# A change to a kernel

A Trainium2 kernel in raw Bass. Each change is traced through the code before it is run; then its result is given, and at the end why.

## The inputs

From the reference program:

~~~python
D_MODEL = 1024
BATCH = 1
SEQ = 256
DEPTH = 2
GRID_W = 64
CTX_LEN = 256
N_HEADS = 8
N_KV_HEADS = 2
HEAD_DIM = 64
GROUP = N_HEADS // N_KV_HEADS
WINDOW = 128
BLOCK = 128
ROPE_BASE = 10000.0
ROPE_FREQS = HEAD_DIM // 4
CONF_W = 256
CONF_K = 31
SC_W = 256
SC_K = 3
FN_W = 256
FN_GROUPS = 4
FN_GROUP_W = FN_W // FN_GROUPS
N_BRANCH = 4
Q_W = N_HEADS * HEAD_DIM
KV_W = N_KV_HEADS * HEAD_DIM
IN_SIZES = (Q_W, KV_W, KV_W, 2 * CONF_W, SC_W, SC_W, SC_W, FN_W, N_BRANCH * D_MODEL)
IN_W = Q_W + 2 * KV_W + 2 * CONF_W + 3 * SC_W + FN_W + N_BRANCH * D_MODEL
D_FF = 2816
FFN_K = 3
EPS = 1e-6
NEG_INF = -1e30
kernel_name = "hybrid_parallel_mixer_dit_block"
_drawn_inputs = setup_inputs
def setup_inputs(seed: int = 0) -> dict:
    key = jax.random.key(seed)
    ks = jax.random.split(key, 25)
    D = D_MODEL
    def nrm(k, shape, s):
        return jax.random.normal(k, shape, jnp.float32) * s
    return {
        "x": nrm(ks[0], (BATCH, SEQ, D), 1.0),
        "c": nrm(ks[1], (BATCH, D), 1.0),
        "ctx": nrm(ks[2], (BATCH, CTX_LEN, D), 1.0),
        "c_ctx": nrm(ks[3], (D,), 1.0),
        "w_ada": nrm(ks[4], (DEPTH, D, 6 * D), 0.5 * D ** -0.5),
        "b_ada": nrm(ks[5], (DEPTH, 6 * D), 0.02),
        "g_mix": 1.0 + nrm(ks[6], (DEPTH, D), 0.02),
        "w_in": nrm(ks[7], (DEPTH, D, IN_W), D ** -0.5),
        "attn_sink": nrm(ks[8], (DEPTH, N_HEADS), 1.0),
        "conf_dw_w": nrm(ks[9], (DEPTH, CONF_K, CONF_W), CONF_K ** -0.5),
        "conf_dw_b": nrm(ks[10], (DEPTH, CONF_W), 0.02),
        "conf_ln_g": 1.0 + nrm(ks[11], (DEPTH, CONF_W), 0.02),
        "conf_ln_b": nrm(ks[12], (DEPTH, CONF_W), 0.02),
        "sc_w": nrm(ks[13], (DEPTH, SC_K, SC_W), SC_K ** -0.5),
        "w_br_attn": nrm(ks[14], (DEPTH, Q_W, D), Q_W ** -0.5),
        "w_br_conf": nrm(ks[15], (DEPTH, CONF_W, D), CONF_W ** -0.5),
        "w_br_sconv": nrm(ks[16], (DEPTH, SC_W, D), SC_W ** -0.5),
        "w_br_fourier": nrm(ks[17], (DEPTH, FN_W, D), FN_W ** -0.5),
        "w_out": nrm(ks[18], (DEPTH, D, D), D ** -0.5),
        "g_ffn": 1.0 + nrm(ks[19], (DEPTH, D), 0.02),
        "w_up": nrm(ks[20], (DEPTH, D, 2 * D_FF), D ** -0.5),
        "ffn_dw_w": nrm(ks[21], (DEPTH, FFN_K, D_FF), FFN_K ** -0.5),
        "ffn_dw_b": nrm(ks[22], (DEPTH, D_FF), 0.02),
        "w_down": nrm(ks[23], (DEPTH, D_FF, D), D_FF ** -0.5),
        "g_final": 1.0 + nrm(ks[24], (D,), 0.02),
    }
def setup_inputs(seed=0):
    import zlib
    import numpy as np
    out = dict(_drawn_inputs(seed))
    spreads = {}
    factors = {'ctx': 3.307,
     'g_mix': 4.827,
     'attn_sink': 8.0,
     'conf_dw_b': 64.0,
     'conf_ln_g': 200.0,
     'conf_ln_b': 200.0,
     'g_ffn': 20.199,
     'ffn_dw_b': 29.533,
     'g_final': 23.077}
    for name, (base, spread) in spreads.items():
        noise = np.random.default_rng([zlib.crc32(name.encode()), seed]).standard_normal(out[name].shape)
        drawn = base * np.exp(spread * noise) if base else spread * noise
        out[name] = __import__('jax').numpy.asarray(drawn.astype(out[name].dtype))
    for name, factor in factors.items():
        out[name] = (out[name] * factor).astype(out[name].dtype)
    return out
~~~

## The kernel

This version passes the check below. Parts that the changes do not touch are left out, as marked.

~~~python
from contextlib import ExitStack
import concourse.bass as bass
from concourse import mybir
F32 = mybir.dt.float32
F32R = mybir.dt.float32r
BF16 = mybir.dt.bfloat16
ALU = mybir.AluOpType
ACT = mybir.ActivationFunctionType
AX = mybir.AxisListType
P = 128
D = 1024
DEPTH = 2
SEQ = 256
CTX = 256
KD = D // P
N_HEADS = 8
HEAD = 64
Q_W, KV_W = 512, 128
CONF_W, CONF_K = 256, 31
SC_W, SC_K = 256, 3
FN_W = 256
D_FF = 2816
HALF_FF = D_FF // 2 // P
EPS = 1e-6
NT = SEQ + CTX
# ... lines 26 to 31 stand in the diff
ADA_L = ADA_A + ADA_B
PHASES = [("in", 18, 8), ("fn", 8, 10), ("sc", 8, 10), ("at", 12, 8), ("cf", 8, 10), ("out", 8, 8),
          ("up0", 22, 8), ("dn0", 8, HALF_FF), ("up1", 22, 8), ("dn1", 8, HALF_FF)]
START, SIZE, LEN = {}, [], {}
for _name, _count, _tiles in PHASES:
    START[_name] = len(SIZE)
    LEN[_name] = _count
    SIZE += [_tiles] * _count
PER_LAYER = len(SIZE)
# ... lines 41 to 54 left out
FILLS = []
# ... lines 56 to 59 left out
PLACE = {_f: _p for _p, _f in enumerate(FILLS)}
# ... lines 61 to 80 left out
    _at += _n
NMAT = _at
SQUARED = {1: 0, 2: 8, 3: 16, 4: 23}
SUMMED = {1: 0, 2: 7, 3: 14, 4: 20}
# ... lines 85 to 90 stand in the diff
        self.slot = n % SLOTS
    def up(self, base, per=4):
        return base if self.i is None else base + per * self.i
    def filled(self, item, ahead=0):
        p = PLACE[(item, self.n + ahead)]
        per = 0 if self.i is None else (PLACE[(item, self.n + ahead + SLOTS)] - p) * 16 // SLOTS
        return p % SLOTS, self.up(16 * (p // SLOTS + 1), per)
def walk(eng, layer, name, step, lead=0, skip=0, keep=0):
    first, count = layer * PER_LAYER + START[name], LEN[name]
    if lead:
        skip = max(skip, -(-lead // SLOTS))
    groups = (count - keep) // SLOTS
    if groups - skip < 2:
        skip = groups = 0
    for idx in range(lead, min(skip * SLOTS, count)):
        step(Step(first + idx, idx))
    if groups:
        with eng.Fori(skip, groups) as i:
            for j in range(SLOTS):
                step(Step(first + j, j, i))
        lead = 0
    for idx in range(max(lead, groups * SLOTS), count):
        step(Step(first + idx, idx))
def program(nc, io):
    ctx = ExitStack()
    with ctx:
        base = -(-nc.sbuf_base // 32) * 32
        top = [base]
        def at(name, shape, dt, offset):
            return nc.alloc_sbuf_tensor_at(name, [P] + shape, dt, offset=offset)
        def place(name, shape, dt=F32):
            size = 4
            for s in shape:
                size *= s
            offset = top[0]
            top[0] += -(-size // 32) * 32
            return at(name, shape, dt, offset)
        SLOT = HALF_FF * P
        raw = place("raw", [SLOTS, SLOT])
        w_hi = place("w_hi", [SLOTS, SLOT], F32R)
        w_lo = place("w_lo", [SLOTS, SLOT], F32R)
        sum_off = top[0]
        ada_sum = place("ada_sum", [2, KD * P])
        X = place("X", [KD, NT])
        h_off = top[0]
        h_hi = place("h_hi", [KD, NT], F32R)
        h_lo = place("h_lo", [KD, NT], F32R)
# ... lines 138 to 143 left out
        q_off = top[0]
# ... lines 145 to 149 left out
        t_off = top[0]
        prob2 = place("prob", [2, NT])
        probT = place("probT", [2, NT])
        sqb = place("sqb", [NT])
# ... lines 154 to 158 left out
        mod = place("mod", [2, ADA_L, 2])
        gsc = place("gsc", [2, 2, KD])
        nsink = place("nsink", [DEPTH * N_HEADS])
        small = place("small", [2, 6, 2])
        band = at("band", [3, P], BF16, top[0])
# ... lines 164 to 169 stand in the diff
        mg_lo = at("mg_lo", [KD, NT], F32R, y_off + 4 * KD * NT)
        assert y_off + 4 * NT * 2 * HALF_FF <= t_off
# ... lines 172 to 177 stand in the diff
        cx = at("cx", [2, 2, SEQ + 2], F32, y_off + 4 * 18 * NT)
# ... lines 179 to 184 stand in the diff
        x_g = at("x_g", [KD, SEQ], F32, h_off)
        y_out = at("y_out", [2, D], F32, h_off + 4 * KD * NT)
        psA = [ctx.enter_context(nc.psum_tensor(f"psA{b}", [P, 512], F32)) for b in range(4)]
        psB = [ctx.enter_context(nc.psum_tensor(f"psB{b}", [P, 512], F32)) for b in range(4)]
        def reduce_bank(n):
            if n < START["fn"]:
                return psB[0]
            return psB[n % 2 + (2 if START["cf"] <= n < START["out"] else 0)]
# ... lines 193 to 198 stand in the diff
        def mix_bank(layer, n):
            return psB[1] if layer and n % 2 else psB[3]
        def turn_bank(layer, half):
            return psB[0 if layer else half]
# ... lines 203 to 206 left out
        def sem(name):
            return ctx.enter_context(nc.semaphore(name))
        raw_full = [sem(f"raw_full{s}") for s in range(SLOTS)]
        first_in = [sem(f"first_in{c}") for c in range(KD)]
        first_mm, first_row, first_turn, first_mod, wide_zero = map(sem, (
# ... lines 212 to 221 stand in the diff
        folded, v_mm, v_done, spread, sq_last, half_done, x_half = map(sem, (
            "folded", "v_mm", "v_done", "spread", "sq_last", "half_done", "x_half"))
        tap_pool = sem("tap_pool")
        csil_done, nsink_done, mod_done, gsc_done = map(sem, ("csil_done", "nsink_done", "mod_done", "gsc_done"))
        sq_done, sq_sum, stat, root, inv, ht, h_head, h_rest = map(sem, (
            "sq_done", "sq_sum", "stat", "root", "inv", "ht", "h_head", "h_rest"))
        pads, rot, rope, fc_mm, fc, fn_mm, fn_head, fn_rest = map(sem, (
            "pads", "rot", "rope", "fc_mm", "fc", "fn_mm", "fn_head", "fn_rest"))
        sc_step, sc_head, sc_rest, sigd = map(sem, ("sc_step", "sc_head", "sc_rest", "sigd"))
        s_mm, negm, expd, den, pn, t_mm, pt, o_mm, o_head, o_rest = map(sem, (
            "s_mm", "negm", "expd", "den", "pn", "t_mm", "pt", "o_mm", "o_head", "o_rest"))
        tap, ln_mean, ln_xc, ln_sq, ln_var, ln_root, ln_inv, ln_n, ln_silu, ln_head, ln_rest = map(sem, (
            "tap", "ln_mean", "ln_xc", "ln_sq", "ln_var", "ln_root", "ln_inv", "ln_n", "ln_silu", "ln_head",
            "ln_rest"))
        m_sum, m_head, m_rest = map(sem, ("m_sum", "m_head", "m_rest"))
        cv, silu, hid_head, hid_rest, fin = map(sem, ("cv", "silu", "hid_head", "hid_rest", "fin"))
        fin_act, x_scaled, x_scaled_last, rows = map(sem, ("fin_act", "x_scaled", "x_scaled_last", "rows"))
# ... lines 239 to 277 left out
        block = ctx.enter_context(nc.Block())
        @block.sync
        def _(sp):
            sp.dma_start(vec[:, :], io["vec"]).then_inc(vecs_in, 16)
# ... lines 282 to 289 stand in the diff
                p = PLACE[("ada", a)]
                slot_free(p)
                sp.dma_start(raw[:, p % SLOTS, 0:KD * P], io["w_ada"][a]).then_inc(raw_full[p % SLOTS], 16)
            for j in range(4):
                sp.dma_start(X[:, 2 * j:2 * j + 2, :], io["x"][:, 2 * j:2 * j + 2, :]).then_inc(x_full[j], 16)
            sp.dma_start(mat[:, 0:MAT["rot"]], io["mat"][:, 0:MAT["rot"]]).then_inc(mats_in, 16)
            for c in range(KD):
                for n in ([0, 1], [2], [3])[c] if c < 3 else []:
                    sp.dma_start(raw[:, n, 0:KD * P], io["w_in0"][n]).then_inc(raw_full[n], 16)
                if c >= FIRST_SLOTS:
                    sp.wait_ge(first_mm, c - FIRST_SLOTS + 1)
                sp.dma_start(ada_first[:, c % FIRST_SLOTS, :, :].rearrange("p k n -> p (k n)"), io["w_first"][c])\
                    .then_inc(first_in[c], 16)
            sp.dma_start(mat[:, MAT["rot"]:NMAT], io["mat"][:, MAT["rot"]:NMAT]).then_inc(mats_late, 16)
            sp.dma_start(acc[:, 0, 0:2 * P], io["band"]).then_inc(band_in, 16)
            for layer in range(DEPTH):
                for name, _, tiles in PHASES:
                    src = io[f"w_{name}{layer}"]
                    def load(st):
# ... lines 309 to 313 left out
                        if st.i is None:
                            sp.dma_start(dst, src[st.idx]).then_inc(raw_full[p % SLOTS], 16)
                            if st.n - AHEAD in ADA_AT:
                                load_ada(ADA_AT[st.n - AHEAD])
# ... lines 318 to 324 stand in the diff
                        sp.wait_ge(tap_pool, POOL_STEPS)
                        sp.wait_ge(o_mm, NB[0])
                        sp.wait_ge(evac, START["at"] + LEN["at"])
                        sp.dma_start(x_in[:, :, :], io["x"]).then_inc(x_again, 16)
            for piece in range(4):
                side, t = divmod(piece, 2)
                sp.wait_ge((fin, fin_act)[t], side + 1)
                sp.dma_start(io["out"][t, :, 512 * side:512 * side + 512], y_out[:, t, 512 * side:512 * side + 512])\
                    .then_inc(stored, 16)
            sp.wait_ge(stored, 16 * 4)
        @block.gpsimd
        def _(pool):
# ... lines 337 to 340 left out
            for layer in range(DEPTH):
                if layer:
                    pool.wait_ge(chunk_done, PER_LAYER)
# ... lines 344 to 347 left out
                n0 = layer * PER_LAYER
# ... lines 349 to 370 left out
                for j in range(CONF_K):
# ... lines 372 to 378 left out
                    pool.tensor_scalar(part, src, w, 0.0, ALU.mult, ALU.add).then_inc(tap_pool, 1)
                    pool.wait_ge(tap_pool, c0 + 2 * j + 1)
                    pool.tensor_tensor(dst, dst, part, ALU.add).then_inc(tap_pool, 1)
                def add(n, idx, o, src):
                    pool.wait_ge(evac, n + idx + 1)
                    dst = branch_sum(layer, o)
                    pool.tensor_tensor(dst, dst, src[:, 0:T], ALU.add).then_inc(m_sum, 1)
# ... lines 386 to 392 left out
                for f in range(2):
                    p0 = HALF_FF * (2 * layer + f)
                    def hidden_rest(st):
                        if st.idx % 2:
                            pair, b = st.idx // 2, (st.idx // 2) % 2
                            pool.wait_ge(hid_head, st.up(p0 + pair + 1, 2))
                            dst = hid_lo[:, bass.ds(st.up(pair, 2), 1), 0:T].rearrange("p a t -> p (a t)")
# ... lines 400 to 405 stand in the diff
                pool.tensor_scalar(x_g[:, kk, :], X[:, kk, 0:SEQ], V("g_final", kk), 0.0, ALU.mult, ALU.add)\
                    .then_inc(x_scaled, 1)
        @block.tensor
        def _(pe):
            def product(out, st, tile, hi, lo, first, last):
                w0 = w_hi[:, st.slot, tile * P:(tile + 1) * P]
                w1 = w_lo[:, st.slot, tile * P:(tile + 1) * P]
                pe.matmul(out, w0, hi, start=first, stop=False)
# ... lines 414 to 421 stand in the diff
                    mm = product(out, st, kk, h_hi[:, kk, 0:T], h_lo[:, kk, 0:T], kk == 0, kk == KD - 1)
                return mm
            def first_product(c):
                pe.wait_ge(first_in[c], 16)
# ... lines 426 to 449 left out
            def reduce_in_front(st):
                if st.i is None and st.n in REDUCE:
                    pe.wait_ge(evac, st.n - SLOTS + 1)
                    reduce_group(REDUCE[st.n], reduce_bank(st.n))
# ... lines 454 to 459 stand in the diff
                for st in sts:
                    begin(st)
                splits = [slice(0, T)] if r is None else [slice(SEQ * s, SEQ * (s + 1)) for s in range(T // SEQ)]
                for s, cols in enumerate(splits):
                    for kk in range(count):
                        if r is not None and s == 0 and norm_streams(r) > 1:
                            if kk == 2:
                                mean_square(r, 1)
                            if kk == 5:
                                spread_inverse(r, 1)
                        pe.wait_ge(ready[0], ready[1] + count * s + kk + 1)
                        for st in sts:
                            mm = product(psA[st.slot][:, cols], st, kk, hi[:, kk, cols], lo[:, kk, cols],
                                         kk == 0, kk == count - 1)
                            if kk == count - 1 and s == len(splits) - 1:
                                mm.then_inc(chunk_done, 1)
# ... lines 476 to 493 left out
            def mean_square(r, s):
                if s:
                    pe.wait_ge(root, normed(r, 0))
                for last, squares in enumerate((sqa, sqb)):
                    if last:
                        pe.wait_ge(sq_last, normed(r, s) - 2)
                    else:
                        pe.wait_ge(sq_sum, SUMMED[r] + 6 + s)
                    for b in range(2 * s, 2 * s + 2):
                        mm = pe.matmul(psB[0][:, b:b + 1], squares[:, b * P:(b + 1) * P], M("mean")[:, 0:1],
                                       start=(not last and b == 2 * s), stop=bool(last), skip_group_check=True)
                mm.then_inc(stat, 1)
            def spread_inverse(r, s):
                pe.wait_ge(inv, normed(r, s))
                for b in range(2 * s, 2 * s + 2):
                    mm = pe.matmul(spread_bank[s][:, b * P:(b + 1) * P], root_col[:, b:b + 1].to_broadcast([P, P]),
                                   M("ident"), start=True, stop=True)
                mm.then_inc(spread, 1)
            def norm_stat(r):
                mean_square(r, 0)
                spread_inverse(r, 0)
# ... lines 515 to 543 left out
            for layer in range(DEPTH):
                n0 = layer * PER_LAYER
# ... lines 546 to 569 left out
                for idx in range(AHEAD if layer else FIRST_LEAD, LEN["in"]):
# ... lines 571 to 576 left out
                    cols = NT if both_streams else T
# ... lines 578 to 731 left out
                def project(st):
# ... lines 733 to 738 left out
                    for kk in range(KD):
                        mm = product(psA[st.slot][:, 0:T], st, kk, mg_hi[:, kk, 0:T], mg_lo[:, kk, 0:T],
                                     kk == 0, kk == KD - 1)
                    mm.then_inc(chunk_done, 1)
# ... lines 743 to 761 stand in the diff
                        if st.idx >= KD - 2 and T == NT and f == 1:
                            if st.idx == KD - 1:
                                last_pair(st, hid_hi, hid_lo, HALF_FF, 2)
                            return
# ... lines 766 to 770 left out
                        mm.then_inc(chunk_done, 1)
# ... lines 772 to 803 left out
        def _(act):
            def head(st, tiles):
                if st.i is None and st.n + AHEAD >= TOTAL:
                    return
                r, full = st.filled("w", AHEAD)
                act.wait_ge(raw_full[r], full)
                if st.n >= 1:
                    act.wait_ge(chunk_done, st.up(st.n))
                s = (st.n + AHEAD) % SLOTS
                act.activation(w_hi[:, s, 0:tiles * P], raw[:, r, 0:tiles * P], ACT.Copy).then_inc(head_done, 1)
            def size(st, layer, name):
                return SIZE[START[name]] if st.i is not None else SIZE[(st.n + AHEAD) % PER_LAYER]
            def early_table(func):
                act.activation(spare[:, 0:1], V("one", 0), func)
            def square(count, o, T, direct, before):
# ... lines 819 to 823 left out
                act.activation((sqa if direct else sqb)[:, 0:T], src, ACT.Square).then_inc(sq_done, 1)
            def last_squares(r, written):
# ... lines 826 to 828 left out
                act.activation(sqb[:, 0:SEQ], X[:, KD - 1, 0:SEQ], ACT.Square).then_inc(sq_last, 1)
            def stream_square(r, o, s, written):
                cols = slice(SEQ * s, SEQ * (s + 1))
# ... lines 832 to 835 left out
            def norm_root(r, s):
                act.wait_ge(stat, normed(r, s))
                act.activation(root_col[:, 2 * s:2 * s + 2], psB[0][:, 2 * s:2 * s + 2], ACT.Sqrt,
                               bias=V("eps", 0)).then_inc(root, 1)
            def last_pair(name, r, st6, st7, layer):
                head(st6, size(st6, layer, name))
                square(8 * r + 5, 5, NT, False, (evac, st6.n))
                early_table(ACT.Sqrt)
                stream_square(r, 6, 0, (x_half, 2 * r - 1))
                stream_square(r, 7, 0, (x_half, 2 * r))
# ... lines 846 to 853 stand in the diff
                    for kk in range(KD):
                        if norm_streams(r) > 1 and s == 0 and kk == 2:
                            stream_square(r, 7, 1, (evac, START["up0"] if r == 1 else PER_LAYER))
                        if norm_streams(r) > 1 and s == 0 and kk == 5:
                            norm_root(r, 1)
                        shifted_head(layer, which, s, kk)
            def shifted_head(layer, which, s, kk):
                cols = slice(s * SEQ, (s + 1) * SEQ)
                act.wait_ge(ht, 16 * (2 * layer + which) + KD * s + kk + 1)
                act.activation(h_hi[:, kk, cols], tmp[kk % 2][:, cols], ACT.Identity,
                               bias=mod[:, layer, 24 * which + kk, s:s + 1]).then_inc(h_head, 1)
# ... lines 865 to 871 left out
            for kk in range(KD):
# ... lines 873 to 877 left out
                act.activation(buf[:, 0:NT], X[:, kk, 0:NT], ACT.Square).then_inc(first_sq, 1)
# ... lines 879 to 883 left out
            for c in range(KD):
# ... lines 885 to 890 left out
                for s in range(2):
                    cols = slice(s * SEQ, (s + 1) * SEQ)
# ... lines 893 to 895 left out
            for layer in range(DEPTH):
                n0 = layer * PER_LAYER
# ... lines 898 to 942 left out
                def share(k):
                    b = b0 + k
                    for half in range(2):
                        act.wait_ge(den, 2 * b + 2)
                        act.activation(prob2[:, half, 0:wide(layer, k)], prob2[:, half, 0:wide(layer, k)], ACT.Copy,
                                       scale=small[:, b % 2, 4, half:half + 1]).then_inc(pn, 1)
# ... lines 949 to 1001 left out
                for idx in range(LEN["at"]):
# ... lines 1003 to 1010 left out
                    if idx == 7:
                        act.wait_ge(ln_var, layer + 1)
                        act.activation(sqb[:, 0:T], psB[0][:, 0:T], ACT.Sqrt, bias=V("eps", 0),
                                       scale=float(D // CONF_W)).then_inc(ln_root, 1)
                    if idx == 8:
                        for c in range(2):
                            act.wait_ge(ln_n, 2 * layer + c + 1)
                            act.activation(acc[:, c, 0:T], acc[:, c, 0:T], ACT.Silu, bias=V("ln_b", 2 * layer + c),
                                           scale=V("ln_g", 2 * layer + c)).then_inc(ln_silu, 1)
                        for c in range(2):
                            act.wait_ge(ln_silu, 2 * layer + c + 1)
                            act.activation(yc_hi[:, c, 0:T], acc[:, c, 0:T], ACT.Copy).then_inc(ln_head, 1)
                    if part < 2:
                        act.wait_ge(chunk_done, st.n + 1)
# ... lines 1025 to 1030 left out
                for idx in range(LEN["cf"]):
                    gate("cf", 3)(Step(n0 + START["cf"] + idx, idx))
                merged_head(KD - 1)
                def squares(name, r):
                    def step(st):
# ... lines 1036 to 1043 stand in the diff
                    for st in sts[:-2] if T == NT else sts:
                        squares(name, r)(st)
                    if T == NT:
                        last_pair(name, r, sts[-2], sts[-1], layer)
                all_squares("out", 2 * layer + 1)
                norm(layer, 1)
                for f in range(2):
                    p0 = HALF_FF * (2 * layer + f)
                    def hidden_head(n, pair, b):
                        act.wait_ge(evac, n)
# ... lines 1054 to 1067 stand in the diff
                            act.wait_ge(evac, st.up(st.n))
                            act.activation(tmp[b][:, 0:T], tmp[b][:, 0:T], ACT.Silu).then_inc(silu, 1)
                    walk(act, layer, f"up{f}", lift, skip=1 if layer else LEN["up0"], keep=AHEAD)
                    hidden_head(n0 + START[f"dn{f}"], HALF_FF - 1, (HALF_FF - 1) % 2)
# ... lines 1072 to 1076 left out
            act.wait_ge(inv, normed(2 * DEPTH, 0))
            for side in range(2):
                act.wait_ge(rows, 2 * side + 2)
                act.activation(y_out[:, 1, 512 * side:512 * side + 512], row_bank[2 * side + 1][:, :], ACT.Copy,
                               scale=root_col[:, 1:2]).then_inc(fin_act, 1)
        @block.vector
        def _(dve):
            def rest(st, tiles):
                if st.i is None and st.n + AHEAD >= TOTAL:
                    return
                s = (st.n + AHEAD) % SLOTS
                r, _ = st.filled("w", AHEAD)
                dve.wait_ge(head_done, st.up(st.n + AHEAD + 1))
                dve.tensor_tensor(w_lo[:, s, 0:tiles * P], raw[:, r, 0:tiles * P],
                                  w_hi[:, s, 0:tiles * P].bitcast(F32), ALU.subtract).then_inc(rest_done, 1)
            def size(st, name):
                return SIZE[START[name]] if st.i is not None else SIZE[(st.n + AHEAD) % PER_LAYER]
# ... lines 1094 to 1119 left out
            def read_mod(g, bank):
# ... lines 1121 to 1124 left out
                ps = bank[:, 0:2 * KD].rearrange("p (v c) -> p v c", v=2)
# ... lines 1126 to 1145 left out
            def add_square(count, T):
                r, o = divmod(count, 8)
                if 0 < o < 7:
# ... lines 1149 to 1151 left out
                    dve.tensor_tensor(sqa[:, 0:T], sqa[:, 0:T], sqb[:, 0:T], ALU.add).then_inc(sq_sum, 1)
            def add_stream_square(r, s):
                cols = slice(SEQ * s, SEQ * (s + 1))
                dve.wait_ge(sq_done, SQUARED[r] + 7 + s)
                dve.wait_ge(sq_sum, SUMMED[r] + 5 + s)
                dve.tensor_tensor(sqa[:, cols], sqa[:, cols], sqb[:, cols], ALU.add).then_inc(sq_sum, 1)
            def stream_residual(r, st, s):
                cols = slice(SEQ * s, SEQ * (s + 1))
                if s:
                    dve.wait_ge(chunk_done, st.n + 1)
# ... lines 1162 to 1172 left out
                add_stream_square(r, 0)
                stream_residual(r, st7, 0)
                inverse_root(r, 0)
                stream_residual(r, st6, 1)
# ... lines 1177 to 1191 stand in the diff
                                rest(st7, size(st7, name))
                            if kk == 2:
                                add_stream_square(r, 1)
                                stream_residual(r, st7, 1)
# ... lines 1196 to 1199 left out
                        if kk >= 1:
                            shifted_rest(layer, which, s, kk - 1)
            def scaled(layer, which, s, kk):
                r, cols = 2 * layer + which, slice(s * SEQ, (s + 1) * SEQ)
# ... lines 1204 to 1210 stand in the diff
                dve.scalar_tensor_tensor(h_lo[:, kk, cols], tmp[kk % 2][:, cols], mod[:, layer, 24 * which + kk, s:s + 1],
                                         h_hi[:, kk, cols].bitcast(F32), ALU.add, ALU.subtract).then_inc(h_rest, 1)
            dve.wait_ge(vecs_in, 16)
            dve.tensor_scalar(nsink[:, :], vec[:, VEC["sink"]:VEC["sink"] + DEPTH * N_HEADS], -1.0, None, ALU.mult)\
# ... lines 1215 to 1228 left out
            dve.wait_ge(spread, 2)
            for c in range(KD):
                dve.wait_ge(first_turn, c + 1)
                dve.tensor_scalar(mod[:, 0, c, :], psB[2][:, 0:2], V("b_ada", c), None, ALU.add)
                dve.tensor_scalar(gsc[:, 0, :, c], psB[2][:, 2:4], first_bias[:, c:c + 1], V("g_mix", c),
                                  ALU.add, ALU.mult).then_inc(first_mod, 1)
# ... lines 1235 to 1237 left out
                for s in range(2):
                    cols = slice(s * SEQ, (s + 1) * SEQ)
                    dve.scalar_tensor_tensor(tmp[c % 2][:, cols], X[:, c, cols], gsc[:, 0, s, c:c + 1],
                                             spread_bank[s][:, cols], ALU.mult, ALU.mult).then_inc(ht, 1)
                for s in range(2):
                    cols = slice(s * SEQ, (s + 1) * SEQ)
# ... lines 1244 to 1248 left out
            for layer in range(DEPTH):
                n0 = layer * PER_LAYER
# ... lines 1251 to 1255 left out
                for idx in range(LEN["in"]):
# ... lines 1257 to 1263 left out
                    ps = psA[st.slot]
# ... lines 1265 to 1352 left out
                def branch(name, b, place=None):
                    def step(st):
# ... lines 1355 to 1378 left out
                        ps = (psB[st.n % 2] if b == 3 else mix_bank(layer, st.n))[:, 0:T]
# ... lines 1380 to 1448 left out
                def residual(name, which, r, ada_col):
                    def step(st):
# ... lines 1451 to 1453 left out
                        dve.wait_ge(chunk_done, st.up(st.n + 1))
                        o = st.up(st.idx)
                        for s in range(S):
                            bank = psA[st.slot]
                            cols = slice(s * SEQ, (s + 1) * SEQ)
                            old = x_in if layer == 0 and name == "out" else X
                            if st.i is None:
                                dst, src = X[:, st.idx, cols], old[:, st.idx, cols]
                                g = mod[:, layer, ada_col + st.idx, s:s + 1]
                            else:
                                dst = X[:, bass.ds(o, 1), cols].rearrange("p a t -> p (a t)")
                                src = dst
# ... lines 1466 to 1471 stand in the diff
                if layer == 0:
                    dve.wait_ge(x_again, 16)
                def all_residuals(name, r, ada_col):
                    sts = [Step(n0 + START[name] + idx, idx) for idx in range(LEN[name])]
                    for st in sts[:-2] if T == NT else sts:
                        residual(name, 1, r, ada_col)(st)
                    if T == NT:
                        last_pair(name, r, sts[-2], sts[-1])
                all_residuals("out", 2 * layer + 1, 16)
                norm(layer, 1)
# ... lines 1482 to 1491 stand in the diff
                            t3, p3 = both(tmp[b][:, 0:T], T), both(ps, T)
                            dve.wait_ge(cv, st.up(c0 + 1, 4))
                            dve.scalar_tensor_tensor(t3[:, :, 1:SEQ], p3[:, :, 0:SEQ - 1], Vd("ffn_w", st.up(w, 6)),
                                                     t3[:, :, 1:SEQ], ALU.mult, ALU.add).then_inc(cv, 1)
                            dve.wait_ge(cv, st.up(c0 + 2, 4))
                            dve.scalar_tensor_tensor(t3[:, :, 0:SEQ - 1], p3[:, :, 1:SEQ],
                                                     Vd("ffn_w", st.up(w + 2, 6)), t3[:, :, 0:SEQ - 1],
                                                     ALU.mult, ALU.add).then_inc(evac, 1)
                        else:
                            dve.wait_ge(silu, st.up(p0 + pair + 1, 2))
                            if st.i is not None or pair >= 2:
                                dve.wait_ge(hid_rest, st.up(p0 + pair - 1, 2))
                            dve.tensor_tensor(sig[b][:, 0:T], ps, tmp[b][:, 0:T], ALU.mult).then_inc(evac, 1)
# ... lines 1505 to 1521 left out
def constants():
# ... lines 1523 to 1542 left out
    scale = 1.0 / np.sqrt(SEQ * 64)
# ... lines 1544 to 1556 left out
def kernel(**inputs):
# ... lines 1558 to 1562 left out
        kk, mm = w.shape
# ... lines 1564 to 1576 left out
    def put(name, cols, off=0):
# ... lines 1578 to 1598 left out
    for layer in range(DEPTH):
        w = a["w_in"][layer]
        at = np.cumsum([0, Q_W, KV_W, KV_W, 2 * CONF_W, SC_W, SC_W, SC_W, FN_W])
# ... lines 1602 to 1614 left out
        up = tiles(a["w_up"][layer]).reshape(2, 2, HALF_FF, KD, P, P)
# ... lines 1616 to 1625 left out
~~~

## The check

Each version is built for the chip and then run in the instruction-level simulator with its race detector on. The run must end, and the outputs must be finite and agree with the reference within bounds. A version can fail by a data race, a semaphore race, a deadlock, NaN or inf, wrong values, a read of memory that it has not written, or a refusal by the build. The simulator fills memory that was never written with NaN and refuses most reads of bytes that still belong to an earlier tile.

## Change 1, to the kernel above

~~~diff
--- before.py
+++ after.py
@@ -26,6 +26,7 @@
 PAD = (CONF_K - 1) // 2
 SLOTS = 4
 AHEAD = 3
+BARE = SEQ + 2
 TAPS = 2 * CONF_K
 POOL_STEPS = 2 * CONF_K
 ADA_A, ADA_B = 16, 32
@@ -85,6 +86,11 @@
 MEAN_IN, SPREAD_IN = 5, 10
 def normed(r, s):
     return (2 * r if r < 4 else 7) + s + 1
+UP1 = PER_LAYER + START["up0"]
+def beside(n):
+    return AHEAD <= n - UP1 < 2 * AHEAD
+def rested(n):
+    return n + 1 - (AHEAD if n >= UP1 + 2 * AHEAD else 0)
 class Step:
     def __init__(self, n, idx, i=None):
         self.n, self.idx, self.i = n, idx, i
@@ -164,6 +170,7 @@
         top[0] += 2 * 3 * P
         root_col = place("root_col", [NT // P])
         spare = place("spare", [1])
+        lead_shift = place("lead_shift", [AHEAD])
         ada_part = place("ada_part", [2, P * KD // 32])
         assert top[0] <= nc.sbuf_usable_end, (top[0], nc.sbuf_usable_end)
         mg_hi = at("mg_hi", [KD, NT], F32R, y_off)
@@ -172,6 +179,9 @@
         hid_hi = at("hid_hi", [HALF_FF, NT], F32R, y_off)
         hid_lo = at("hid_lo", [HALF_FF, NT], F32R, y_off + 4 * HALF_FF * NT)
         x_in = at("x_in", [KD, NT], F32, q_off)
+        bare_hi = at("bare_hi", [KD, BARE], F32R, q_off)
+        bare_lo = at("bare_lo", [KD, BARE], F32R, q_off + 4 * KD * BARE)
+        assert q_off + 8 * KD * BARE <= t_off
         ada_first = at("ada_first", [FIRST_SLOTS, KD, 2 * P], F32, y_off)
         assert y_off + 4 * FIRST_SLOTS * KD * 2 * P <= q_off + 4 * 5 * NT
         pc = at("pc", [2, NT], F32, y_off + 4 * 16 * NT)
@@ -179,6 +189,8 @@
         tmp = [at(f"tmp{b}", [NT], F32, t_off + 4 * NT * b) for b in range(2)]
         sig = [at(f"sig{b}", [NT], F32, t_off + 4 * NT * (2 + b)) for b in range(2)]
         qsig = [q[:, b, :] for b in range(2)]
+        inverse_row = sqb[:, SEQ:NT]
+        lead_row = [tmp[0][:, SEQ:NT], sig[0][:, SEQ:NT], tmp[1][:, SEQ:NT]]
         gtmp = [at(f"gtmp{b}", [NT], F32, sum_off + 4 * NT * b) for b in range(2)]
         gsig = [at(f"gsig{b}", [NT], F32, sum_off + 4 * NT * (2 + b)) for b in range(2)]
         assert 4 * NT * 4 <= 4 * 2 * KD * P
@@ -193,6 +205,7 @@
         spread_bank = [psB[3], psB[0]]
         out_bank = psB[2]
         last_bank = [psB[2], psB[1]]
+        lead_bank = [psB[1], psB[2], psA[(PER_LAYER + START["up0"] + 2) % SLOTS]]
         row_bank = [psB[1], psB[2], psB[3], psA[0]]
         def gate_bank(layer, n):
             return psA[2 * layer + n % 2]
@@ -212,10 +225,12 @@
             "first_mm", "first_row", "first_turn", "first_mod", "wide_zero"))
         first_sq, first_sum = sem("first_sq"), sem("first_sum")
         mats_late = sem("mats_late")
+        bare_head, bare_rest, inverse_in, lead_shifted, lead_scaled = map(sem, (
+            "bare_head", "bare_rest", "inverse_in", "lead_shifted", "lead_scaled"))
         x_full = [sem(f"x_full{j}") for j in range(4)]
         mats_in, vecs_in, x_again, stored = map(sem, ("mats_in", "vecs_in", "x_again", "stored"))
         band_in, band_done, gated = map(sem, ("band_in", "band_done", "gated"))
-        head_done, rest_done = sem("head_done"), sem("rest_done")
+        head_done, rest_done, beside_done = sem("head_done"), sem("rest_done"), sem("beside_done")
         chunk_done = sem("chunk_done")
         evac = sem("evac")
         ada_acc, reduced = sem("ada_acc"), sem("ada_reduced")
@@ -282,8 +297,10 @@
             def slot_free(p, shift=0):
                 if p >= SLOTS:
                     item, m = FILLS[p - SLOTS]
-                    if item == "w":
-                        sp.wait_ge(rest_done, m + 1 + shift)
+                    if item == "w" and beside(m):
+                        sp.wait_ge(beside_done, m - UP1 - AHEAD + 1)
+                    elif item == "w":
+                        sp.wait_ge(rest_done, rested(m) + shift)
                     else:
                         sp.wait_ge(ada_acc, ADA_STEPS[m])
             def load_ada(a):
@@ -318,7 +335,7 @@
                         else:
                             sp.dma_start(dst, src[bass.ds(st.up(st.idx), 1)].rearrange("a p n -> p (a n)"))\
                                 .then_inc(raw_full[p % SLOTS], 16)
-                    walk(sp, layer, name, load, skip=LEN[name] if layer == 0 or name == "in" else 0)
+                    walk(sp, layer, name, load, skip=LEN[name] if layer == 0 or name == "in" else 3 if name == "up0" else 0)
                     if layer == 0 and name == "cf":
                         sp.wait_ge(chunk_done, START["fn"] + 1)
                         sp.wait_ge(tap, CONF_K)
@@ -400,6 +417,13 @@
                             src = hid_hi[:, bass.ds(st.up(pair, 2), 1), 0:T].rearrange("p a t -> p (a t)")
                             pool.tensor_tensor(dst, sig[b][:, 0:T], src.bitcast(F32), ALU.subtract)\
                                 .then_inc(hid_rest, 1)
+                    if layer and f == 0:
+                        for n in range(UP1 + AHEAD, UP1 + 2 * AHEAD):
+                            p = PLACE[("w", n)]
+                            pool.wait_ge(head_done, n + 1)
+                            pool.tensor_tensor(w_lo[:, n % SLOTS, 0:KD * P], raw[:, p % SLOTS, 0:KD * P],
+                                               w_hi[:, n % SLOTS, 0:KD * P].bitcast(F32), ALU.subtract)\
+                                .then_inc(beside_done, 1)
                     walk(pool, layer, f"up{f}", hidden_rest)
             for kk in range(KD - 1):
                 pool.wait_ge(evac, PER_LAYER + START["dn1"] + kk + 1)
@@ -414,8 +438,12 @@
                 pe.matmul(out, w0, lo, start=False, stop=False)
                 return pe.matmul(out, w1, hi, start=False, stop=last)
             def begin(st):
-                pe.wait_ge(rest_done, st.up(st.n + 1))
-                if st.n >= SLOTS:
+                if st.i is None and beside(st.n):
+                    pe.wait_ge(beside_done, st.n - UP1 - AHEAD + 1)
+                else:
+                    pe.wait_ge(rest_done, st.up(rested(st.n)))
+                free = st.i is None and st.n - UP1 in (SLOTS, SLOTS + 1)
+                if st.n >= SLOTS and not free:
                     pe.wait_ge(evac, st.up(st.n - SLOTS + 1))
             def from_h(st, T, out):
                 for kk in range(KD):
@@ -454,6 +482,21 @@
             def reduction_read(st, late=0):
                 if st.i is None and st.n - late in REDUCE:
                     pe.wait_ge(mod_done, POS[REDUCE[st.n - late]] + 1)
+            def bare_lead(r):
+                sts = [Step(PER_LAYER + START["up0"] + j, j) for j in range(AHEAD)]
+                for st in sts:
+                    begin(st)
+                for kk in range(KD):
+                    if kk == 1:
+                        mean_square(r, 0)
+                    if kk == 3:
+                        spread_inverse(r, 0)
+                    pe.wait_ge(bare_rest, kk + 2)
+                    for st in sts:
+                        mm = product(lead_bank[st.idx][:, 0:BARE], st, kk, bare_hi[:, kk, :], bare_lo[:, kk, :],
+                                     kk == 0, kk == KD - 1)
+                        if kk == KD - 1:
+                            mm.then_inc(chunk_done, 1)
             def lead(layer, name, T, count, hi, lo, ready, r=None):
                 first = layer * PER_LAYER + START[name]
                 sts = [Step(first + j, j) for j in range(AHEAD)]
@@ -743,19 +786,26 @@
                     reduction_read(st, 1)
                 lead(layer, "out", T, KD, mg_hi, mg_lo, (m_rest, 8 * layer))
                 walk(pe, layer, "out", project, lead=AHEAD)
-                if layer:
-                    norm_stat(2 * layer + 1)
                 for f in range(2):
                     def lift(st):
                         reduce_in_front(st)
                         begin(st)
-                        from_h(st, T, psA[st.slot][:, 0:T]).then_inc(chunk_done, 1)
+                        if layer and f == 0 and st.idx == AHEAD:
+                            for kk in range(KD):
+                                pe.wait_ge(h_rest, 48 + kk + 1)
+                                mm = product(psA[st.slot][:, 0:T], st, kk, h_hi[:, kk, 0:T], h_lo[:, kk, 0:T],
+                                             kk == 0, kk == KD - 1)
+                            mm.then_inc(chunk_done, 1)
+                        else:
+                            from_h(st, T, psA[st.slot][:, 0:T]).then_inc(chunk_done, 1)
                         reduction_read(st, 1)
                     straight = LEN["up0"] if layer == 0 else 0
                     if f == 0:
-                        lead(layer, "up0", T, KD, h_hi, h_lo, (h_rest, 16 * (2 * layer + 1)),
-                             2 * layer + 1)
-                        walk(pe, layer, "up0", lift, lead=AHEAD, skip=straight)
+                        if layer:
+                            bare_lead(2 * layer + 1)
+                        else:
+                            lead(layer, "up0", T, KD, h_hi, h_lo, (h_rest, 16), 1)
+                        walk(pe, layer, "up0", lift, lead=AHEAD, skip=straight or 2)
                     else:
                         walk(pe, layer, "up1", lift, skip=straight)
                     def lower(st):
@@ -846,8 +896,35 @@
                 norm_root(r, 0)
                 head(st7, size(st7, layer, name))
                 stream_square(r, 6, 1, (evac, st6.n + 1))
+            def bare_shift():
+                act.wait_ge(gsc_done, 3)
+                for c in range(SEQ, BARE):
+                    op = act.activation(bare_hi[:, :, c:c + 1].rearrange("p k o -> p (k o)"), mod[:, 1, 24:24 + KD, 0],
+                                        ACT.Copy)
+                op.then_inc(bare_head, 1)
+            def bare(o):
+                act.activation(bare_hi[:, o, 0:SEQ], X[:, o, 0:SEQ], ACT.Copy, scale=gsc[:, 1, 0, o:o + 1])\
+                    .then_inc(bare_head, 1)
+            def covered_norm():
+                up = PER_LAYER + START["up0"]
+                norm_root(3, 0)
+                head(Step(up, 0), KD)
+                act.wait_ge(spread, normed(3, 0))
+                act.activation(inverse_row, spread_bank[0][:, 0:SEQ], ACT.Copy).then_inc(inverse_in, 1)
+                for kk in range(KD):
+                    if kk == 6:
+                        head(Step(up + 1, 1), KD)
+                    shifted_head(1, 1, 0, kk)
+                for j in range(AHEAD):
+                    act.wait_ge(chunk_done, up + j + 1)
+                    act.activation(lead_shift[:, j:j + 1], lead_bank[j][:, SEQ:SEQ + 1], ACT.Copy)\
+                        .then_inc(lead_shifted, 1)
+                head(Step(up + 2, 2), KD)
             def norm(layer, which):
                 r = 2 * layer + which
+                if r == 3:
+                    covered_norm()
+                    return
                 if norm_streams(r) == 1:
                     norm_root(r, 0)
                 for s in range(norm_streams(r) - (r == 2)):
@@ -1036,8 +1113,14 @@
                         head(st, size(st, layer, name))
                         if st.idx:
                             square(8 * r + st.idx - 1, st.idx - 1, T, st.idx == 1, (evac, st.n))
+                            if r == 3:
+                                if st.idx == 1:
+                                    bare_shift()
+                                bare(st.idx - 1)
                         if st.idx == KD - 1:
                             last_squares(r, (evac, st.n + 1))
+                            if r == 3:
+                                bare(KD - 1)
                     return step
                 def all_squares(name, r):
                     sts = [Step(n0 + START[name] + idx, idx) for idx in range(LEN[name])]
@@ -1054,14 +1137,20 @@
                         dst = hid_hi[:, bass.ds(pair, 1), 0:T].rearrange("p a t -> p (a t)")
                         act.activation(dst, sig[b][:, 0:T], ACT.Copy).then_inc(hid_head, 1)
                     def lift(st):
-                        head(st, size(st, layer, f"up{f}"))
+                        covered = layer and f == 0 and st.i is None and st.idx < AHEAD
+                        if not covered:
+                            head(st, size(st, layer, f"up{f}"))
                         pair, b = st.idx // 2, (st.idx // 2) % 2
                         if st.idx % 2 == 0:
                             if st.i is not None or st.idx:
                                 hidden_head(st.up(st.n), st.up(pair - 1, 2), 1 - b)
-                            act.wait_ge(chunk_done, st.up(st.n + 1))
+                            if covered:
+                                act.wait_ge(lead_scaled, 2 * st.idx + 2)
+                            else:
+                                act.wait_ge(chunk_done, st.up(st.n + 1))
                             act.wait_ge(evac, st.up(st.n - 2))
-                            act.activation(tmp[b][:, 0:T], psA[st.slot][:, 0:T], ACT.Identity,
+                            act.activation(tmp[b][:, 0:T], lead_row[st.idx] if covered else psA[st.slot][:, 0:T],
+                                           ACT.Identity,
                                            bias=Vd("ffn_b", st.up(p0 + pair, 2)),
                                            scale=Vd("ffn_w", st.up(3 * (p0 + pair) + 1, 6))).then_inc(cv, 1)
                         else:
@@ -1177,15 +1266,32 @@
             def inverse_root(r, s):
                 dve.wait_ge(root, normed(r, s))
                 dve.reciprocal(root_col[:, 2 * s:2 * s + 2], root_col[:, 2 * s:2 * s + 2]).then_inc(inv, 1)
+            def bare_rest_of(o):
+                dve.wait_ge(bare_head, o + 2)
+                dve.scalar_tensor_tensor(bare_lo[:, o, 0:SEQ], X[:, o, 0:SEQ], gsc[:, 1, 0, o:o + 1],
+                                         bare_hi[:, o, 0:SEQ].bitcast(F32), ALU.mult, ALU.subtract)\
+                    .then_inc(bare_rest, 1)
+            def bare_shift_rest():
+                dve.wait_ge(bare_head, 1)
+                for c in range(SEQ, BARE):
+                    op = dve.tensor_tensor(bare_lo[:, :, c:c + 1].rearrange("p k o -> p (k o)"), mod[:, 1, 24:24 + KD, 0],
+                                           bare_hi[:, :, c:c + 1].rearrange("p k o -> p (k o)").bitcast(F32),
+                                           ALU.subtract)
+                op.then_inc(bare_rest, 1)
             def norm(layer, which):
                 r = 2 * layer + which
                 name = "dn1" if r == 2 else "out"
+                if r == 3:
+                    bare_rest_of(KD - 1)
                 st7 = Step(START[name] + KD - 1, KD - 1)
                 if norm_streams(r) == 1:
                     inverse_root(r, 0)
                 dve.wait_ge(gsc_done, r)
                 for s in range(norm_streams(r) - (r == 2)):
-                    dve.wait_ge(spread, normed(r, s))
+                    if r == 3:
+                        dve.wait_ge(inverse_in, 1)
+                    else:
+                        dve.wait_ge(spread, normed(r, s))
                     for kk in range(KD + 1):
                         if norm_streams(r) > 1 and s == 0:
                             if kk == 1:
@@ -1204,7 +1310,8 @@
                 if kk >= 2:
                     dve.wait_ge(h_rest, 16 * r + KD * s + kk - 1)
                 dve.scalar_tensor_tensor(tmp[kk % 2][:, cols], X[:, kk, cols], gsc[:, which, s, kk:kk + 1],
-                                         spread_bank[s][:, cols], ALU.mult, ALU.mult).then_inc(ht, 1)
+                                         inverse_row if r == 3 else spread_bank[s][:, cols],
+                                         ALU.mult, ALU.mult).then_inc(ht, 1)
             def shifted_rest(layer, which, s, kk):
                 r, cols = 2 * layer + which, slice(s * SEQ, (s + 1) * SEQ)
                 dve.wait_ge(h_head, 16 * r + KD * s + kk + 1)
@@ -1466,6 +1573,10 @@
                                 g = mod[:, layer, bass.ds(o + ada_col, 1), s:s + 1].rearrange("p a b -> p (a b)")
                             op = dve.scalar_tensor_tensor(dst, bank[:, cols], g, src, ALU.mult, ALU.add)
                         op.then_inc(evac, 1)
+                        if r == 3 and st.idx:
+                            if st.idx == 1:
+                                bare_shift_rest()
+                            bare_rest_of(st.idx - 1)
                         if layer == 0:
                             ada_behind(st)
                     return step
@@ -1482,10 +1593,21 @@
                 for f in range(2):
                     p0 = HALF_FF * (2 * layer + f)
                     def lift(st):
-                        rest(st, size(st, f"up{f}"))
                         pair, b = st.idx // 2, (st.idx // 2) % 2
-                        ps = psA[st.slot][:, 0:T]
-                        dve.wait_ge(chunk_done, st.up(st.n + 1))
+                        if layer and f == 0 and st.i is None and st.idx < AHEAD:
+                            ps = lead_row[st.idx]
+                            dve.wait_ge(chunk_done, st.n + 1)
+                            dve.wait_ge(lead_shifted, st.idx + 1)
+                            dve.tensor_tensor(ps, lead_bank[st.idx][:, 0:SEQ], inverse_row, ALU.mult)\
+                                .then_inc(lead_scaled, 1)
+                            dve.wait_ge(lead_scaled, 2 * st.idx + 1)
+                            dve.tensor_scalar(ps, ps, lead_shift[:, st.idx:st.idx + 1], None, ALU.add)\
+                                .then_inc(lead_scaled, 1)
+                            dve.wait_ge(lead_scaled, 2 * st.idx + 2)
+                        else:
+                            rest(st, size(st, f"up{f}"))
+                            ps = psA[st.slot][:, 0:T]
+                            dve.wait_ge(chunk_done, st.up(st.n + 1))
                         if st.idx % 2 == 0:
                             w = 3 * p0 + 3 * pair
                             c0 = 2 * p0 + 2 * pair
~~~

### Trace

1. Inventory, in diff order.
- Constants: `BARE = 258`; `UP1`, `beside`, `rested`.
- SBUF: `lead_shift`; `bare_hi`/`bare_lo` at `q_off`; `inverse_row` in `sqb`; `lead_row` in the upper halves of `tmp`/`sig`.
- PSUM: `lead_bank` = psB[1], psB[2], psA[2].
- Six semaphores: `bare_head`, `bare_rest`, `inverse_in`, `lead_shifted`, `lead_scaled`, `beside_done`.
- sync: `slot_free` uses `beside`/`rested`; up0 walk skip 3.
- gpsimd: three `w_lo` subtractions.
- tensor: `begin`, `bare_lead`, `lift`, skip 2.
- scalar: `bare_shift`, `bare`, `covered_norm`, covered `lift`.
- vector: `bare_rest_of`, `bare_shift_rest`, norm from `inverse_row`, covered `lift` without `rest`.

2. Numbers. START is in 0, fn 18, sc 26, at 34, cf 46, out 54, up0 62, dn0 84, up1 92, dn1 114; PER_LAYER 122. UP1 = 184, slot 0. `beside` holds for 187, 188, 189. `rested(n)` is n+1 below 190 and n-2 from 190.

3. Count of `rest_done`. Vector steps 181 to 183 rest weights 184 to 186, giving 187. Covered steps 184 to 186 skip `rest`. Step 187 rests weight 190, giving 188 = `rested(190)`. Exact.

4. Does the tensor loop use the wrong base? `walk` with lead 3, skip 2, 5 groups unrolls idx 3 to 7, then loops i = 2..4 with base n = 184+j. There `st.up(rested(st.n))` is 185+j+4i: for real n = 192 it is 193, while the exact need is 190. The wait is three too strong. 193 means weight 195 is rested, which vector does at lift 192 before `chunk_done`. That needs `head_done` 196, which scalar gives at lift 192 after `chunk_done` 192, i.e. after product 191. No cycle: product 192 follows head and rest of 195. At the end, n = 203 needs 204, the rest of 206 at lift 203. Same order holds. dn0 starts at base 206, where `rested` is exact. The lookahead is lost but nothing stops.

5. Does sync then cycle? Skip 3 unrolls idx 0 to 11. Loads 191 to 193 wait `beside_done` 1 to 3; load 194 waits `rested(190)` = 188. The loop starts at 196, base m = 180+j; if the left-out shift is 4i, load 196 waits for 193, the rest of weight 195. Load 197 waits for the rest of 196, already loaded. Every such wait is on an earlier weight, so it moves. The shift argument itself stands in left-out lines.

6. gpsimd subtraction. It waits `head_done` n+1; head(n) waited for `raw_full` and for the previous product in that slot: head(up) waits `chunk_done` 184, head(up+1) 185, head(up+2) 186. Thus `raw` is filled and `w_lo` slots 3, 0, 1 are free. Sync reloads those raw slots only after `beside_done`. Three counts, one writer.

7. Can head(up+1) at kk == 6 in scalar block? It needs `chunk_done` 185 from `bare_lead`, which needs `bare_rest` 9. Scalar issued `bare(7)` before `covered_norm`; vector issues `bare_rest_of(7)` first in norm. The stat chain is `mean_square` at kk 1, `norm_root`, `inverse_root`, `spread_inverse` at kk 3: none waits on h. It moves.

8. Bare counts. `bare_shift` gives `bare_head` 1, `bare(o)` gives o+2; vector waits o+2 and gives `bare_rest` 1, then o+2. Tensor waits kk+2, covering the shift columns by kk 0. X[o] is read by scalar after `evac` in `square`/`last_squares`, and by vector after scalar's `bare_head`, so the vector's own write is ordered through another engine. `gsc_done` 3 covers `gsc[:, 1]` and `mod` 24..31. Its producer is left out; the old norm waited for the same 3 after the out steps, so whether it comes by out step 1 is not printed in full, though `ada_behind` is called for layer 0.

9. Memory of `bare`. Each is 8*258*4 = 8256 bytes, 16512 in all, asserted within `t_off`. Could `mg_*` or `hid_lo` overlap? `mg_*` ends at `y_off`+32768. `ada_first` must end by q_off+10240, but FIRST_SLOTS is left out, so `q_off` cannot be formed. cx, placed at y_off+36864, and pc lie above mg in any case. A tail of `hid_lo` may reach past `q_off`; its late chunks are written only after products of late up0 steps, long after `bare_lead`. q readers of attention precede `evac` 177, on which scalar waited before `bare_shift`.

10. Banks. Tensor's begin(186) waits `evac` 183, past the last reader of psA[2] (182) and past every cf and attention reader. psB[0] and psB[3] keep stat and spread. Steps 188 and 189 skip the evac wait: psA[0] and psA[1] were last read by 180 and 181, since 184 and 185 sit in psB; step 187 already waited `evac` 184. Step 190 waits `evac` 187, covering psA[2]. Each of the three interleaved lead groups has its own bank, so no `first_mm` of one clears another. N = 258 fits one bank.

11. Do scalar and vector collide in a lead bank? Scalar reads column 256 and increments `lead_shifted`; vector waits `lead_shifted` idx+1 before reading the same bank. Scalar's next read is another bank. psB[3] is read by scalar alone, after `spread` 7. Closed.

12. Covered lift. `lead_scaled` is 2, 4, 6 after idx 0, 1, 2; self waits 1, 3, 5 guard the in-place add. Scalar waits 2 and 6 for idx 0 and 2. It writes `tmp[0][:, 0:256]` while norm's reads of tmp on vector precede `lead_scaled`; vector is strict FIFO per the Trainium skill's TensorE page, and that increment comes from a later vector instruction. In layer 1's up0 steps, with T = SEQ, the upper halves have no other use. `inverse_row` is upper `sqb`; layer 1 squares stop at 256.

13. Does the unrolled test hold? Scalar has skip 1, so idx 0..3 are unrolled. Vector's walk line is left out; idx 0..2 must be unrolled there, and nothing printed contradicts it.

14. Values. h = X·gsc·inv + shift. The lead yields W(X·gsc), multiplied by the per-column inverse, plus W·shift from column 256: the same sum. Column 257 is a copy. The hi/lo split subtracts the rounded head from the same product. Vector reads one PSUM operand only.

15. h in step 187 waits 48+kk+1, matching norm's `h_rest`. Later steps follow in tensor order. `lead_shift` adds 32 bytes under the assert.

16. Weighing. The riskiest items are the overstrong `rested` in the loop, closed by vector resting n+3 before waiting for product n, and the lead bank reads, closed by `dve.wait_ge(lead_shifted, st.idx + 1)`. The residue is the unseen vector walk and the gsc producer. No fault is established; a pass is forecast.

Verdict before the run: it passes the check (chance of passing: 82 in 100).

### Result

The version passed the check.

## Why change 1 passed

A near version failed with a semaphore race:

~~~text
SemaphoreRace: DVE (I-13602) increments semaphore 137:rest_done from 190 to 191 and is not ordered after SP (I-14023)'s wait for it >= 188, which can be met by Pool (I-1478) (incremented it to 188) and also by this update: on hardware the wait may pass after either.
~~~

From that version to this one:

~~~diff
--- before.py
+++ after.py
@@ -87,4 +87,9 @@
 def normed(r, s):
     return (2 * r if r < 4 else 7) + s + 1
+UP1 = PER_LAYER + START["up0"]
+def beside(n):
+    return AHEAD <= n - UP1 < 2 * AHEAD
+def rested(n):
+    return n + 1 - (AHEAD if n >= UP1 + 2 * AHEAD else 0)
 class Step:
     def __init__(self, n, idx, i=None):
@@ -226,5 +231,5 @@
         mats_in, vecs_in, x_again, stored = map(sem, ("mats_in", "vecs_in", "x_again", "stored"))
         band_in, band_done, gated = map(sem, ("band_in", "band_done", "gated"))
-        head_done, rest_done = sem("head_done"), sem("rest_done")
+        head_done, rest_done, beside_done = sem("head_done"), sem("rest_done"), sem("beside_done")
         chunk_done = sem("chunk_done")
         evac = sem("evac")
@@ -293,6 +298,8 @@
                 if p >= SLOTS:
                     item, m = FILLS[p - SLOTS]
-                    if item == "w":
-                        sp.wait_ge(rest_done, m + 1 + shift)
+                    if item == "w" and beside(m):
+                        sp.wait_ge(beside_done, m - UP1 - AHEAD + 1)
+                    elif item == "w":
+                        sp.wait_ge(rest_done, rested(m) + shift)
                     else:
                         sp.wait_ge(ada_acc, ADA_STEPS[m])
@@ -329,5 +336,5 @@
                             sp.dma_start(dst, src[bass.ds(st.up(st.idx), 1)].rearrange("a p n -> p (a n)"))\
                                 .then_inc(raw_full[p % SLOTS], 16)
-                    walk(sp, layer, name, load, skip=LEN[name] if layer == 0 or name == "in" else 0)
+                    walk(sp, layer, name, load, skip=LEN[name] if layer == 0 or name == "in" else 3 if name == "up0" else 0)
                     if layer == 0 and name == "cf":
                         sp.wait_ge(chunk_done, START["fn"] + 1)
@@ -412,11 +419,10 @@
                                 .then_inc(hid_rest, 1)
                     if layer and f == 0:
-                        for n in range(n0 + START["up0"] + AHEAD, n0 + START["up0"] + 2 * AHEAD):
+                        for n in range(UP1 + AHEAD, UP1 + 2 * AHEAD):
                             p = PLACE[("w", n)]
                             pool.wait_ge(head_done, n + 1)
-                            pool.wait_ge(rest_done, n)
                             pool.tensor_tensor(w_lo[:, n % SLOTS, 0:KD * P], raw[:, p % SLOTS, 0:KD * P],
                                                w_hi[:, n % SLOTS, 0:KD * P].bitcast(F32), ALU.subtract)\
-                                .then_inc(rest_done, 1)
+                                .then_inc(beside_done, 1)
                     walk(pool, layer, f"up{f}", hidden_rest)
             for kk in range(KD - 1):
@@ -433,6 +439,9 @@
                 return pe.matmul(out, w1, hi, start=False, stop=last)
             def begin(st):
-                pe.wait_ge(rest_done, st.up(st.n + 1))
-                free = st.i is None and st.n - PER_LAYER - START["up0"] in (SLOTS, SLOTS + 1)
+                if st.i is None and beside(st.n):
+                    pe.wait_ge(beside_done, st.n - UP1 - AHEAD + 1)
+                else:
+                    pe.wait_ge(rest_done, st.up(rested(st.n)))
+                free = st.i is None and st.n - UP1 in (SLOTS, SLOTS + 1)
                 if st.n >= SLOTS and not free:
                     pe.wait_ge(evac, st.up(st.n - SLOTS + 1))
@@ -797,5 +806,5 @@
                         else:
                             lead(layer, "up0", T, KD, h_hi, h_lo, (h_rest, 16), 1)
-                        walk(pe, layer, "up0", lift, lead=AHEAD, skip=straight)
+                        walk(pe, layer, "up0", lift, lead=AHEAD, skip=straight or 2)
                     else:
                         walk(pe, layer, "up1", lift, skip=straight)
~~~

The fragile place is the counting of `w_lo` subtractions once Pool takes weights 187 to 189. In the near version Pool's `tensor_tensor` ended in `.then_inc(rest_done, 1)`, on the semaphore DVE also increments. SP's wait for 188, which frees the raw slot of weight 187, could then be met by Pool's increment to 188 or by DVE's. The message reports a break of this rule: an increment that a wait did not count but that could also meet it, as DVE's could here, must be ordered after the wait or after the increments that the wait counted. DVE's `rest` for weight 190 waits only for `head_done` 191, which scalar gives after `chunk_done` 187, so nothing printed ties it to Pool. If DVE came first, SP could overwrite weight 187's raw data before Pool read it (not run).

Here Pool increments `beside_done` alone and DVE alone increments `rest_done`. `rested` removes the three: weight 186 gives 187, weight 190 gives 188 = `rested(190)`. `slot_free` and `begin` send 187 to 189 to `beside_done`.

The test in `begin` needs unrolled steps. `skip=straight or 2` unrolls tensor steps 187 to 191, and sync's skip of 3 unrolls loads 184 to 195. The loops keep a base below 190, so their waits are three too high: product 192 needs 193, the rest of weight 195, which DVE does at lift 192 before waiting for that product.

On a chip. No chip run of this version is shown, and a pass in the simulator leaves that open.

The trace in hindsight. The forecast was right. Steps 3 to 6 decided it: the exact count ("giving 188 = `rested(190)`"), the overstrong loop waits shown free of a cycle, and "Three counts, one writer" for `beside_done`. What the trace did not say is that `rest_done` too keeps a single writer, or that sharing it as the near version did would race; step 16 ranked the loop waits and lead bank reads higher. Step 13 rested on the left-out vector walk, step 8 on the left-out producer of `gsc_done`, step 5 on the left-out shift argument, and step 9 on an unformed `q_off` and the timing of late `hid_lo` chunks. The pass settles these doubts for the simulator only.

To carry over. When part of a counted job moves to another engine, give it its own semaphore unless each increment that a wait does not count is ordered after that wait or after the increments it counts, then recount every wait on the old one, including waits inside loops whose base value lies before the moved range.
